# A change to a kernel

A Trainium2 kernel in Tile. Each change is traced through the code before it is run; then its result is given, and at the end why.

## The inputs

From the reference program:

~~~python
D_MODEL = 1024
BATCH = 1
SEQ = 512
DEPTH = 2
GRID_W = 64
CTX_LEN = 256
EPS = 1e-6
NA_HEAD_DIM = 64
NA_HEADS = D_MODEL // (2 * NA_HEAD_DIM)
NA_WIN_ROWS = 8
NA_WIN_COLS = 16
NA_W = NA_HEADS * NA_HEAD_DIM
GDN_HEAD_DIM = 128
GDN_HEADS = D_MODEL // (2 * GDN_HEAD_DIM)
GDN_W = GDN_HEADS * GDN_HEAD_DIM
GDN_CONV = 5
GDN_CHUNK = 64
EVEN_IN = 3 * NA_W + 4 * GDN_W + 4 * GDN_HEADS
EVEN_MIX = NA_W + GDN_W
MLA_V = 128
MLA_HEADS = D_MODEL // MLA_V
MLA_NOPE = 128
MLA_ROPE = 64
MLA_Q_RANK = 384
MLA_KV_RANK = 256
MLA_IN = MLA_Q_RANK + MLA_KV_RANK + MLA_ROPE
MLA_QBLOCK = 128
ROPE_THETA = 10000.0
PEER_KEYS = 128
PEER_EXPERTS = PEER_KEYS * PEER_KEYS
PEER_HEADS = 8
PEER_TOPK = 16
PEER_DKEY = 256
PEER_BLOCK = 128
N_EVEN = (DEPTH + 1) // 2
N_ODD = DEPTH // 2
kernel_name = 'hybrid_na_gdn_mla_peer_diffusion_trunk'
~~~

The reference program's inputs, by name, type and shape:

~~~text
x: float32 [1, 512, 1024]
c: float32 [1, 1024]
ctx: float32 [1, 256, 1024]
c_ctx: float32 [1024]
ada_w: float32 [2, 1024, 6144]
ada_b: float32 [2, 6144]
norm1_g: float32 [2, 1024]
norm2_g: float32 [2, 1024]
final_g: float32 [1024]
even_w_in: float32 [1, 1024, 3600]
even_conv_w: float32 [1, 5, 1536]
gdn_a_log: float32 [1, 2, 4]
gdn_dt_bias: float32 [1, 2, 4]
gdn_norm_g: float32 [1, 128]
na_rpb: float32 [1, 8, 15, 31]
even_w_out: float32 [1, 1024, 1024]
mla_w_in: float32 [1, 1024, 704]
mla_q_g: float32 [1, 384]
mla_kv_g: float32 [1, 256]
mla_w_uq: float32 [1, 384, 1536]
mla_w_ukv: float32 [1, 256, 2048]
mla_w_out: float32 [1, 1024, 1024]
peer_w_q: float32 [2, 1024, 2048]
peer_sub_keys: float32 [2, 8, 2, 128, 128]
peer_u: float32 [2, 16384, 1024]
peer_v: float32 [2, 16384, 1024]
~~~

## The kernel

This version passes the check below. Parts that the changes do not touch are left out, as marked.

~~~python
from contextlib import ExitStack, contextmanager
from itertools import chain, islice
import numpy as np
import concourse.bass as bass
import concourse.tile as tile
from concourse import mybir
F32 = mybir.dt.float32
BF16 = mybir.dt.bfloat16
I32 = mybir.dt.int32
F32R = mybir.dt.float32r
U32 = mybir.dt.uint32
AF = mybir.ActivationFunctionType
ALU = mybir.AluOpType
AX = mybir.AxisListType
PSUM = bass.MemoryType.PSUM
P = 128
D = 1024
KD = 8
NX = 512
# ... lines 20 to 22 left out
NLEV = 7
FILL = range(P - 20, P)
ND = 3
# ... lines 26 to 32 left out
class Trunk:
# ... lines 34 to 36 left out
        self.I = ins
# ... lines 38 to 45 left out
    def banks(self, name, rot, acc=0, side=0):
        with self.tc.tile_pool(name=name + "_ps", bufs=1, space=PSUM) as p:
            old, self.psum = getattr(self, "psum", None), (p, rot, acc, side)
            yield
            self.psum = old
    def ps(self, name):
        p, rot = self.psum[:2]
        return p.tile([P, 512], F32, tag="ps", name=name, bufs=rot)
    def acc(self, name):
        return self.psum[0].tile([P, 512], F32, tag="acc", name=name, bufs=self.psum[2])
    def side(self, name):
        return self.psum[0].tile([P, 512], F32, tag="side", name=name, bufs=self.psum[3])
    def mm(self, out, lhsT, rhs, start=True, stop=True):
        self.nc.tensor.matmul(out, lhsT, rhs, start=start, stop=stop)
    def tr(self, out, in_):
        self.nc.tensor.transpose(out, in_, self.ident)
# ... lines 62 to 86 left out
    def rsqrt(self, pool, a, n, name, mul=1.0):
        nc = self.nc
        v = pool.tile([P, n], F32, tag="rs_v", name=name + "_v")
        nc.vector.tensor_scalar(v, a, mul, EPS, op0=ALU.mult, op1=ALU.add)
        y = pool.tile([P, n], F32, tag="rs_y", name=name + "_y")
        nc.scalar.activation(y, v, AF.Sqrt)
        nc.vector.reciprocal(y, y)
        t = pool.tile([P, n], F32, tag="rs_t", name=name + "_t")
        nc.vector.tensor_mul(t, y, y)
        nc.vector.tensor_mul(t, t, v)
        nc.vector.tensor_scalar(t, t, -0.5, 1.5, op0=ALU.mult, op1=ALU.add)
        r = pool.tile([P, n], F32, tag="rs_r", name=name + "_r")
        nc.vector.tensor_mul(r, y, t)
        return r
# ... lines 101 to 121 left out
    def ada(self, pool, layer, groups, ps):
        nc = self.nc
        for g in groups:
            nm = f"{layer}{g}"
            acc = ps("ada_ps" + nm)
# ... lines 127 to 149 left out
    def ada_cols(self, layer):
        self.cols = self.rowpool.tile([P, 4, P], F32, tag="cols", name="cols")
        with self.tc.tile_pool(name=f"ac{layer}", bufs=1) as pool:
# ... lines 153 to 161 left out
    def bcast(self, pool, layer, g, half, s, name, tag, **kw):
        t = pool.tile([P, D], F32, tag=tag, name=name, **kw)
        for c in range(2):
            r = 64 * half + 32 * c + s
            self.nc.sync.dma_start(t[:, c * 512:(c + 1) * 512],
                                   self.rowd[layer][g][r:r + 1, :].to_broadcast([P, 512]))
        return t
    def ssq(self, pool, xs, nm):
        nc = self.nc
        s = pool.tile([P, len(xs)], F32, tag="ssq", name=nm + "_ssq")
        for i, x in enumerate(xs):
            j = pool.tile([P, x.shape[-1]], BF16, tag="sqj", name=nm + f"_sqj{i}")
            nc.scalar.activation(j, x, AF.Square, accum_out=s[:, i:i + 1])
        return s
    def norm1(self, xs, s, hT, nm):
        nc = self.nc
        n = len(xs)
        with self.tc.tile_pool(name=nm + "_n1", bufs=1, side="right") as tp:
            xs = self.load_x(tp, xs, nm + "_x")
# ... lines 181 to 194 left out
    def tokmaj(self, w, cols, hT, t, name, kt=KD):
# ... lines 196 to 212 left out
        for i, (s, w, _) in enumerate(parts):
# ... lines 214 to 227 left out
    def na(self, hT, n, s, yT, nm):
# ... lines 229 to 232 left out
        with ExitStack() as st:
# ... lines 234 to 237 left out
            kTs, vts, accs, prs, pTs, bias = {}, {}, {}, {}, {}, {}
# ... lines 239 to 262 left out
            def scores(hp, t, a):
                h = 2 * hp + a
                nq = nm + f"_{h}_{t}"
                q = qp2[hp % 2][:, a, t * P:(t + 1) * P]
                sp = self.ps(nq + "_s")
# ... lines 268 to 286 left out
            def values(hp, t):
                if t == 0:
                    accs[hp] = self.acc(nm + f"_pv{hp}")
                acc = accs[hp]
# ... lines 291 to 305 left out
            a4 = st.enter_context(self.tc.tile_pool(name=nm + "_na4", bufs=4, side="right"))
# ... lines 307 to 349 left out
        gc, ge, be = tl("_gc"), tl("_ge"), tl("_be")
# ... lines 351 to 369 left out
    def gdn_proj(self, hT, n, c1, w2, nm):
# ... lines 371 to 385 left out
        def conv(i):
# ... lines 387 to 404 left out
            for a in range(2):
                dst = cv[a] if kind == 2 else data[hp]["qT" if kind == 0 else "kT"][:, a, :]
# ... lines 407 to 410 left out
        def turn(i):
            hp, kind = items[i]
            for a in range(2):
                src, sq = cvs.pop((i, a))
                self.tick(src, 4)
                if kind < 2:
                    for t in range(nt):
                        o = t * 8 + kind * 4 + 2 * hp + a
                        self.mm(ss[:, o:o + 1], sq[:, t * P:(t + 1) * P], self.ones[:, 0:1])
                if kind > 0:
                    pt = self.ps(nm + f"_tt{i}{a}")
                    for t in range(nt):
                        self.tr(pt[:, t * P:(t + 1) * P], src[:, t * P:(t + 1) * P])
                    self.evac(data[hp]["kt" if kind == 1 else "vt"][:, :, a, :],
                              pt[:, :n].rearrange("p (t d) -> p t d", d=P))
        def gate(hp, w):
# ... lines 427 to 456 left out
    def gdn(self, data, G, n, s, yT, nm):
        with ExitStack() as st:
            c1 = st.enter_context(self.tc.tile_pool(name=nm + "_gc1", bufs=1, side="right"))
# ... lines 460 to 468 left out
    def gdn_stream(self, dat, G, n, s, hp, oa, c1, nm):
# ... lines 470 to 477 left out
        for step in range(nt):
# ... lines 479 to 482 left out
            first = s == 1 and step == 0
# ... lines 484 to 522 left out
            for lev in range(1, NLEV):
# ... lines 524 to 533 left out
                last = lev == NLEV - 1
# ... lines 535 to 541 left out
                else:
# ... lines 543 to 545 left out
                    for i, (d, a, h, ts) in enumerate(probs):
                        self.tr(px[:, sl(i)], X[:, d, a])
                    nc.scalar.copy(Y, V4(px))
            bv, bk, ke, qd = Bt, Pm, T, eR
            for d in range(2):
                t = tt[d]
                hs = slice(2 * hp, 2 * hp + 2)
# ... lines 553 to 556 left out
            yield
            if not first:
                wk = X
                pw = self.ps(na + "pw")
                for i, (d, a, h, ts) in enumerate(probs):
# ... lines 562 to 564 left out
            for i, (d, a, h, ts) in enumerate(probs):
                self.mm(pu[:, sl(i)], Y[:, d, a], bv[:, d, a], stop=first)
                if not first:
                    self.mm(pu[:, sl(i)], wk[:, d, a], S[:, d, a], start=False)
            u = A
            nc.scalar.copy(u, V4(pu))
            yield
            po = self.ps(na + "po")
            for i, (d, a, h, ts) in enumerate(probs):
                if not first:
                    self.mm(po[:, sl(i)], qd[:, d, a], S[:, d, a], stop=False)
                self.mm(po[:, sl(i)], PT[:, d, a], u[:, d, a], start=first)
            for d in range(2):
                src = V4(po)[:, d]
                if step < nt // 2:
                    nc.scalar.copy(oa[:, tt[d]], src)
                else:
                    nc.vector.tensor_add(oa[:, tt[d]], oa[:, tt[d]], src)
            if not (s == 0 and step == nt - 1):
                pS = self.ps(na + "pS")
                for i, (d, a, h, ts) in enumerate(probs):
                    self.mm(pS[:, sl(i)], ke[:, d, a], u[:, d, a])
                if first:
                    nc.vector.tensor_copy(S, V4(pS))
                else:
                    for i, (d, a, h, ts) in enumerate(probs):
                        nc.vector.scalar_tensor_tensor(S[:, d, a], S[:, d, a], G["be"][:, tt[d], d, h:h + 1],
                                                       pS[:, sl(i)], op0=ALU.mult, op1=ALU.add)
            yield
    def gdn_out(self, oa, gz, rq, n, hp, yT, c1, nm):
# ... lines 595 to 602 left out
        for _ in range(2):
            nc.vector.tensor_mul(S3(ss), S3(ss), rq)
        r = self.rsqrt(c1, ss, nt * 2, nm + "_on", 1.0 / (128 * 128))
        nc.vector.scalar_tensor_tensor(S3(r), S3(r), 128.0 ** -0.5, rq, op0=ALU.mult, op1=ALU.mult)
        for t in range(nt):
            for a in range(2):
                nc.vector.scalar_tensor_tensor(oa[:, t, a], oa[:, t, a], r[:, 2 * t + a:2 * t + a + 1],
                                               gz[:, t, a], op0=ALU.mult, op1=ALU.mult)
        for a in range(2):
            p = self.ps(nm + f"_oT{a}")
            for t in range(nt):
                self.tr(p[:, t * P:(t + 1) * P], oa[:, t, a])
            self.evac(yT[:, 4 + 2 * hp + a, :], p[:, :n])
    def out_proj(self, yT, w, layer, s, xs, dst, nm, xT, nd):
        nc = self.nc
# ... lines 618 to 626 stand in the diff
                                      .rearrange("(k p) n -> p k n", p=P))
# ... lines 628 to 654 stand in the diff
                for g in range(2):
                    p = self.ps(nm + f"_o{t}h2T{g}")
                    for kb in range(4):
                        self.tr(p[:, kb * P:(kb + 1) * P], h[:, (4 * g + kb) * P:(4 * g + kb + 1) * P])
                    d = lambda q: q[:, 4 * g:4 * g + 4, t * P:(t + 1) * P]
# ... lines 660 to 670 stand in the diff
        nt = len(xs)
        n = nt * P
        R = dict(bufs=1, side="right")
# ... lines 674 to 680 stand in the diff
                    hT = hp_.tile([P, KD, n], F32, name=nm + "_hT")
                    self.norm1(xs, s, hT, nm)
                    yield
                    yield from self.na(hT, n, s, yT, nm)
                    gd = gst.enter_context(tc.tile_pool(name=nm + "_gd", bufs=1))
                    with tc.tile_pool(name=nm + "_gp", bufs=4, side="right") as w2:
                        data, G = self.gdn_proj(hT, n, gd, w2, nm)
                self.gdn(data, G, n, s, yT, nm)
            xT = open_xT()
            out += xT
            self.out_proj(yT, self.I["even_w_out"], 0, s, xs, dst, nm, xT, nd)
    def odd_mixer(self, xs, cs, dst, open_xT, gathered):
        nc = self.nc
        w_in, w_uq, w_ukv = self.I["mla_w_in"], self.I["mla_w_uq"], self.I["mla_w_ukv"]
        scale = 192.0 ** -0.5
        NK = NX + NC_
        with ExitStack() as st:
# ... lines 698 to 704 stand in the diff
            pool = qst.enter_context(self.tc.tile_pool(name="mla", bufs=1, side="right"))
            kr = self.pair(pool, [P, NK], "kr", "kr")
            ckvT = self.pair(pool, [P, 2, NK], "ckvT", "ckvT")
            with ExitStack() as ist:
                ip, hc, hx, ht = [ist.enter_context(self.tc.tile_pool(name=q, bufs=1))
                                  for q in ("mla_in", "mla_hc", "mla_hx", "mla_ht")]
                i2 = ist.enter_context(self.tc.tile_pool(name="mla_in2", bufs=2))
                qg = ip.tile([P, 3], F32, name="qg")
                nc.sync.dma_start(qg, self.I["mla_qg"])
                nc.vector.tensor_scalar_mul(qg, qg, scale)
# ... lines 715 to 723 left out
                def rope(dst, src, cols, nme):
                    n = cols.stop - cols.start
# ... lines 726 to 728 left out
                    nc.vector.tensor_mul(t, p[:, :n], sin[:, cols])
                    nc.gpsimd.tensor_mul(src, src, cos[:, cols])
                    nc.vector.tensor_add(dst, src, t)
                qp = qst.enter_context(self.tc.tile_pool(name="mla_q", bufs=1, side="right"))
                qn = qp.tile([P, 8, NX], F32, name="qn")
                qr = qp.tile([P, 4, NX], F32, name="qr")
                hTx = hx.tile([P, KD, ND * P], F32, name="m_hTx")
                def part(s, hp, nt, off, hT):
# ... lines 737 to 741 left out
                    for lo, w_ in segs:
                        wt = self.load_w(w_in, lo, w_, nm + f"_wi{lo}")
                        for t in range(nt):
                            p = self.tokmaj(wt, w_, hT, t, nm + f"_pi{lo}_{t}")
# ... lines 746 to 748 left out
                    yield
                    qo = off - NC_
                    cols = slice(qo, qo + n)
                    jobs = [(384, 640, 2, ckvT, kvg, off)]
                    if not s:
                        jobs.append((0, 384, 3, cqT, qg, qo))
                    for lo, hi, nb, dstT, gain, o in jobs:
                        r = self.rsqrt(hp, self.ssq(hp, [q[:, lo - f0:hi - f0] for q in p_sb], nm + f"_r{lo}"), nt,
# ... lines 757 to 760 left out
                    for t in range(nt):
                        kk = i2.tile([P, 2, 64], F32, tag="krt", name=nm + f"_krt{t}", bufs=3)
                        nc.vector.tensor_copy(kk, p_sb[t][:, 640 - f0:704 - f0].unsqueeze(1).to_broadcast([P, 2, 64]))
                        kks.append(kk)
                    yield
                    p = self.ps(nm + "_krp")
                    for t in range(nt):
                        self.tr(p[:, t * P:(t + 1) * P], kks[t].rearrange("p a b -> p (a b)"))
# ... lines 769 to 773 left out
                    for lo, hi, nb, dstT, gain, o in jobs:
                        for b in range(nb):
                            p = self.ps(nm + f"_cT{lo}_{b}")
# ... lines 777 to 788 left out
                    for c in range(2):
                        wt = self.load_w(w_uq, 1024 + c * 256, 256, nm + f"_wuqr{c}", kt=3)
# ... lines 791 to 799 left out
                    for c in range(4):
                        wt = self.load_w(w_uq, c * 256, 256, nm + f"_wuq{c}", kt=3)
# ... lines 802 to 807 left out
                nxt = lambda g: next(g, None)
# ... lines 809 to 818 left out
                self.drain()
# ... lines 820 to 828 left out
            with self.tc.tile_pool(name="mla_at", bufs=2) as ap, self.tc.tile_pool(name="mla_a4", bufs=3) as a4:
                kns, vts, accs, prs, pTs, ws, qns, qrs = [{} for _ in range(8)]
# ... lines 831 to 858 left out
                def scores(h, t):
                    nq = f"mq{h}_{t}"
# ... lines 861 to 904 left out
            xT = open_xT()
            self.out_proj(yT, self.I["mla_w_out"], 1, 0, xs, dst, "m", xT, ND)
        return xT
    def peer_route(self, layer, nm, xT, nd, fill=None, beside=iter(())):
        nc = self.nc
        n = xT[0].shape[-1]
        nt = n // P
        res = []
        xh, xl = xT
        with ExitStack() as st:
            pool = st.enter_context(self.tc.tile_pool(name=nm + "_pr", bufs=1))
            p2 = st.enter_context(self.tc.tile_pool(name=nm + "_pr2", bufs=2))
# ... lines 917 to 919 left out
            gate = [pool.tile([P, 8, 16], F32, name=nm + f"_gate{t}") for t in range(nt)]
            order = list(range(nd, nt)) + list(range(nd))
            c1 = st.enter_context(self.tc.tile_pool(name=nm + "_prc", bufs=1))
            c2 = st.enter_context(self.tc.tile_pool(name=nm + "_prc2", bufs=2))
            def half(t, g):
                hs = slice(4 * g, 4 * g + 4)
                return self.combine(c1, c2, V[t], Iu[t], ex[t], gate[t], hs, nm + f"_c{t}{g}")
            with ExitStack() as qst:
                w3 = qst.enter_context(self.tc.tile_pool(name=nm + "_prw", bufs=2))
                if fill:
                    fill()
                q2 = qst.enter_context(self.tc.tile_pool(name=nm + "_prq", bufs=2))
                def query(fg):
                    sk = q2.tile([P, 4, P], F32, tag="sk", name=nm + f"_sk{fg}")
                    nc.sync.dma_start(sk, self.I["peer_sk"][layer, :, fg * 4:fg * 4 + 4, :])
                    qy = q2.tile([P, 4, n], F32, tag="qy", name=nm + f"_qy{fg}")
                    for j in range(4):
                        f = fg * 4 + j
                        raw, wh, wl = [w3.tile([P, KD, P], dt, tag=tag, name=nm + f"_{tag}{f}")
                                       for tag, dt in (("wq", F32), ("wqh", F32R), ("wql", F32R))]
                        nc.sync.dma_start(raw, self.I[f"peer_w_q{layer}"][:, f * P:(f + 1) * P]
                                          .rearrange("(k p) n -> p k n", p=P))
                        nc.scalar.copy(wh, raw)
                        self.pump(nc.gpsimd.tensor_sub(wl, raw, wh), 0)
                        p = self.ps(nm + f"_qy{fg}{j}")
                        for k in range(KD):
                            self.mm(p[:, :n], wh[:, k, :], xh[:, k, :], start=(k == 0), stop=False)
                            self.mm(p[:, :n], wh[:, k, :], xl[:, k, :], start=False, stop=False)
                            self.mm(p[:, :n], wl[:, k, :], xh[:, k, :], start=False, stop=(k == KD - 1))
                        nc.scalar.copy(qy[:, j, :], p[:, :n])
                        aside(1)
                    return qy, sk
                def choose(fg, qy, sk):
                    for t in order:
                        p = self.ps(nm + f"_s{fg}_{t}")
                        for j in range(4):
                            self.mm(p[:, j * P:(j + 1) * P], qy[:, j, t * P:(t + 1) * P], sk[:, j, :])
                        sc = q2.tile([P, 4, P], F32, tag="sc", name=nm + f"_sc{fg}_{t}", bufs=4)
                        nc.scalar.copy(sc, p.rearrange("p (j k) -> p j k", k=P))
# ... lines 959 to 962 left out
                first = []
                def aside(k):
                    while k and first:
                        if next(first[0], 0) == 0:
                            first.pop(0)
                        else:
                            k -= 1
                for fg in range(4):
# ... lines 971 to 973 left out
                    if fg == 1:
                        first += [half(t, 0) for t in order]
                aside(1 << 20)
            def chosen(t):
                yield from half(t, 1)
                e, gt = [q.rearrange("p h k -> p (h k)") for q in (ex[t][:, 0], ex[t][:, 1])], \
                    gate[t].rearrange("p h k -> p (h k)")
                if t >= nd:
                    idx = self.ipool.tile([P, P], I32, tag="idx", name=nm + f"_idx{t}", bufs=2)
# ... lines 983 to 989 stand in the diff
                        self.tr(p[:, q * P:(q + 1) * P], src)
                    picks[t] = c2.tile([P, 3, P], F32, tag="picks", name=nm + f"_picks{t}")
                    nc.vector.tensor_copy(picks[t], p[:, :3 * P].rearrange("p (q t) -> p q t", t=P))
                yield
            picks = {}
            if not nd:
                weave(chain(*[chosen(t) for t in order]), beside)
                return res
            with self.tc.tile_pool(name=nm + "_pg", bufs=2) as g2:
                for t in order[:nt - nd + 1]:
                    weave(chosen(t))
                for t in range(nd):
                    weave(self.peer_gates(g2, picks, t, nm), *([chosen(t + 1)] if t + 1 < nd else []))
        return res
# ... lines 1004 to 1011 left out
    def combine(self, pool, p2, V, Iu, ex, gate, hs, nm):
# ... lines 1013 to 1026 left out
        for h in range(n):
            self.top16(p2, comb[:, h, :], ct[:, h, :], ci[:, h, :], 112, nm + f"_{h}")
            yield
        gt = gate[:, hs]
# ... lines 1031 to 1036 left out
        u = lambda tag, dt=I32: pool.tile([P, n * 16], dt, tag=tag, name=nm + tag)
        c = ci.rearrange("p h k -> p (h k)").bitcast(I32)
# ... lines 1039 to 1044 left out
        nc.vector.tensor_scalar(jm, c, 64, 12, op0=ALU.is_lt, op1=ALU.mult)
# ... lines 1046 to 1048 left out
        If = pool.tile([P, 2 * n, 16], BF16, tag="If", name=nm + "_If")
# ... lines 1050 to 1052 left out
        for q, sel in ((0, isel), (1, jsel)):
# ... lines 1054 to 1057 left out
            yield
# ... lines 1059 to 1061 left out
            yield
    def peer_gather(self, xs, dst, routes, s, layer, nm):
        self.queue.append(self.gather_slots(xs, dst, routes, s, layer, nm))
    def pump(self, anchor, k):
# ... lines 1066 to 1068 left out
        self.owed -= k
        while k and self.queue:
            if next(self.queue[0], None) is None:
                self.queue.pop(0)
            else:
                k -= 1
    def drain(self):
        self.pump(None, 1 << 20)
    def gather_slots(self, xs, dst, routes, s, layer, nm):
        nc, tc = self.nc, self.tc
        U, Vt = self.I[f"peer_u{layer}"], self.I[f"peer_v{layer}"]
        gp = self.gpool
        later = lambda: tc.high_priority(offset=-LATER)
# ... lines 1082 to 1088 stand in the diff
                    self.after(d, self.anchor)
            wait.append((r, use))
            if len(wait) > lag:
                finish(d)
        def finish(d=None):
# ... lines 1094 to 1133 stand in the diff
        self.tc.add_manual_dep(ins.ins, first.ins.name,
                               mybir.DependencyInfo(mybir.DependencyClass.NoSync, mybir.DependencyReason.DATA),
                               reason="pace")
    def tick(self, src, k):
        if not self.queue:
            return
        t = self.gpool.tile([P, 1], F32, tag="tick", name="tick", bufs=2)
        self.pump(self.nc.gpsimd.tensor_copy(t, src[:, 0:1]), k)
    def peer_gates(self, pool, picks, t, nm):
        nc = self.nc
# ... lines 1144 to 1149 left out
        for g in range(4):
            go = pool.tile([P, P, 32], F32, tag="go", name=nm + f"_go{t}{g}")
            for q in range(8):
                t0 = g * 32 + q * 4
                ts = slice(t0, t0 + 4)
                nq = nm + f"{t}_{t0}"
                i2 = pool.tile([P, 4, P], F32, tag="i2", name=nq + "_i2", bufs=4)
                nc.vector.tensor_tensor(i2, pk[:, 1, ts].unsqueeze(2).to_broadcast([P, 4, P]),
                                        self.iota.unsqueeze(1).to_broadcast([P, 4, P]), op=ALU.is_equal)
                o1 = pool.tile([P, P, 4], BF16, tag="o1", name=nq + "_o1", bufs=4)
                nc.vector.tensor_tensor(o1, self.iotam, pb[:, ts].unsqueeze(1).to_broadcast([P, P, 4]),
                                        op=ALU.is_equal)
                i1 = pool.tile([P, 4, P], F32, tag="i1", name=nq + "_i1", bufs=4)
# ... lines 1163 to 1167 left out
                p = self.side(nq + "_pg")
                for e in range(4):
                    self.mm(p[:, e * P:(e + 1) * P], i2[:, e, :], i1[:, e, :])
                nc.scalar.copy(go[:, :, q * 4:q * 4 + 4], p.rearrange("p (e i) -> p i e", e=4))
                if q % 2:
                    yield
            nc.sync.dma_start(self.gdram[4 * t + g], go)
    def expert_scores(self, pool, b, xT, layer, nm, ps):
        nc = self.nc
        n = ND * P
        ur = pool.tile([P, D], F32, tag="ur", name=nm + f"_ur{b}")
        nc.sync.dma_start(ur, self.I[f"peer_uT{layer}"][b])
        uh = pool.tile([P, KD, P], F32R, tag="uh", name=nm + f"_uh{b}")
        ul = pool.tile([P, KD, P], F32R, tag="ul", name=nm + f"_ul{b}")
        uv = ur.rearrange("p (k e) -> p k e", e=P)
        nc.scalar.copy(uh, uv)
        anchor = nc.gpsimd.tensor_sub(ul, uv, uh)
        def go():
            sp = ps(nm + f"_sp{b}")
            for k in range(KD):
                self.mm(sp[:, :n], uh[:, k, :], xT[0][:, k, :n], start=(k == 0), stop=False)
                self.mm(sp[:, :n], uh[:, k, :], xT[1][:, k, :n], start=False, stop=False)
                self.mm(sp[:, :n], ul[:, k, :], xT[0][:, k, :n], start=False, stop=(k == KD - 1))
            ge = pool.tile([P, n], F32, tag="ge", name=nm + f"_ge{b}")
            nc.scalar.activation(ge, sp[:, :n], AF.Gelu)
            return ge
        return go, anchor
    def peer_dense(self, xs, xT, up, layer, nm, done):
        nc = self.nc
        n = ND * P
        with ExitStack() as st:
            r3 = st.enter_context(self.tc.tile_pool(name=nm + "_dr", bufs=2))
            acc = [[self.acc(nm + f"_acc{t}{h}") for h in range(2)] for t in range(ND)]
            gbs = {}
            def load(b):
                if b in FILL:
                    ge = r3.tile([P, n], F32, tag="gel", name=nm + f"_gel{b}")
                    nc.sync.dma_start(ge, self.gedram[FILL.index(b)])
                    go = lambda: ge
                else:
                    go, anchor = self.expert_scores(up, b, xT, layer, nm, self.ps)
                vr = r3.tile([P, D], F32, tag="vr", name=nm + f"_vr{b}")
                nc.sync.dma_start(vr, self.I[f"peer_v{layer}"][b * P:(b + 1) * P, :])
                if b % 4 == 0:
                    gb = r3.tile([P, 4 * ND, 4, 32], F32, tag="gb", name=nm + f"_gb{b}")
                    nc.sync.dma_start(gb, self.gdram[:, :, b:b + 4, :].rearrange("g p i t -> p g i t"))
                    gbs[b // 4] = gb
                vh = r3.tile([P, D], F32R, tag="vh", name=nm + f"_vh{b}", bufs=3)
                vl = r3.tile([P, D], F32R, tag="vl", name=nm + f"_vl{b}", bufs=3)
                nc.scalar.copy(vh, vr)
# ... lines 1218 to 1221 left out
                self.pump(anchor, self.rate[layer] if b not in FILL else 2)
                return go, vh, vl
            def gated(b, ge):
# ... lines 1225 to 1229 left out
                nc.scalar.copy(ah, a)
                nc.vector.tensor_sub(al, a, ah)
                return ah, al
            def apply(b, ah, al, vh, vl):
                f, l = b == 0, b == P - 1
                for t in range(ND):
                    ts = slice(t * P, (t + 1) * P)
                    for h in range(2):
                        hs = slice(h * 512, (h + 1) * 512)
                        self.mm(acc[t][h], ah[:, ts], vh[:, hs], start=f, stop=False)
                        self.mm(acc[t][h], ah[:, ts], vl[:, hs], start=False, stop=False)
                        self.mm(acc[t][h], al[:, ts], vh[:, hs], start=False, stop=l)
# ... lines 1242 to 1251 left out
            if layer:
                self.drain()
            with self.tc.tile_pool(name=nm + "_dg", bufs=1) as tp:
                g2 = self.bcast(tp, layer, 2, 1, 0, nm + "_dg2", "g2")
                for t in range(ND):
                    x = tp.tile([P, D], F32, tag="x", name=nm + f"_dx{t}", bufs=3)
                    nc.sync.dma_start(x, xs[t])
                    for h in range(2):
                        hs = slice(h * 512, (h + 1) * 512)
                        y = tp.tile([P, 512], F32, tag="y", name=nm + f"_dy{t}{h}", bufs=2)
# ... lines 1262 to 1268 stand in the diff
                with self.tc.high_priority(offset=-LATER // 2):
# ... lines 1270 to 1277 stand in the diff
    def build(self):
        nc, tc, I = self.nc, self.tc, self.I
        with ExitStack() as st:
            self.cpool = st.enter_context(tc.tile_pool(name="const", bufs=1))
            self.rowpool = st.enter_context(tc.tile_pool(name="rows", bufs=1))
            dpool = st.enter_context(tc.tile_pool(name="dram", bufs=1, space=bass.MemoryType.DRAM))
            self.gdram = dpool.tile([4 * ND, P, P, 32], F32, name="gdram")
            self.rowd = [[dpool.tile([P, 512], F32, name=f"row{l}{g}") for g in range(3)] for l in range(2)]
            self.ipool = st.enter_context(tc.tile_pool(name="gath", bufs=1, side="right"))
            self.gedram = dpool.tile([len(FILL), P, ND * P], F32, name="gedram")
# ... lines 1288 to 1290 left out
            c1, c2 = self.stream("c1", 2), self.stream("c2", 2)
            x1, x2, x3, x4 = [self.stream(f"x{j}", 4) for j in range(1, 5)]
            x0, y0 = ExitStack(), ExitStack()
            with ExitStack() as l0:
                e = l0.enter_context(tc.tile_pool(name="even", bufs=1, side="right"))
# ... lines 1296 to 1309 left out
                def opener(st, name, n, first=lambda: None):
                    def f():
                        first()
                        p = st.enter_context(tc.tile_pool(name=name, bufs=1))
                        return [p.tile([P, KD, n], F32R, name=name + str(j)) for j in range(2)]
                    return f
                with ExitStack() as cst:
                    with self.banks("cm", 5, 2, 1):
                        ast = ExitStack()
                        ap = ast.enter_context(tc.tile_pool(name="ada", bufs=1))
                        weave(self.ada(ap, 0, (0,), self.ps))
                        self.ada_cols(0)
                        self.aside += [self.ada(ap, 0, (1, 2), self.side), self.ada(ap, 1, (0, 1, 2), self.side)]
                        xT = []
                        weave(self.even_mixer(src[0], c1, 1, "c", opener(cst, "cp_xT", NC_, ast.close), 0, xT))
                    self.dump("c_mix", c1[0])
                    xT0 = xT
                    xT = []
# ... lines 1328 to 1341 stand in the diff
            with self.banks("om", 6, 2):
                xT = self.odd_mixer(x2, c2, x3, opener(y0, "yp_xT", NX), rows.close)
            self.dump("x_mla", x3[0])
            fg = {}
            def last(pool, t, x):
                if t in (0, ND):
                    fg[0] = pool.tile([P, D], F32, name=f"fg{t}")
                    nc.sync.dma_start(fg[0], I["final_g"])
                r = self.rsqrt(pool, self.ssq(pool, [x], f"fin{t}"), 1, f"fin{t}", 1.0 / D)
                o = pool.tile([P, D], F32, tag="o", name=f"o{t}", bufs=2)
# ... lines 1352 to 1358 stand in the diff
                    x = p3.tile([P, D], F32, tag="x", name=f"fx{t}")
                    nc.sync.dma_start(x, x4[t])
                    last(p3, t, x)
def constants():
    i, j = np.arange(P)[:, None], np.arange(P)[None, :]
    f = np.float32
    cum = np.stack([i <= j, i >= j], 1).astype(f)
    end = np.stack([i > j, i < j], 1).astype(f)
    neg = np.where(np.stack([i >= j, i <= j], 1), 0.0, NEG).astype(f)
    lev = []
    for l in range(NLEV):
        b = 1 << l
        lower = (i // (2 * b) == j // (2 * b)) & (i % (2 * b) >= b) & (j % (2 * b) < b)
        lev.append(np.stack([lower.T, lower], 1))
# ... lines 1373 to 1395 left out
def layouts(i):
# ... lines 1397 to 1400 left out
    cc = np.zeros((P, KD, 32), f)
    cc[:, :, 0] = a["c"][0].reshape(KD, P).T
    cc[:, :, 1] = a["c_ctx"].reshape(KD, P).T
# ... lines 1404 to 1455 left out
~~~

## The check

Each version is built for the chip and then run in the instruction-level simulator with its race detector on. The run must end, and the outputs must be finite and agree with the reference within bounds. A version can fail by a data race, a semaphore race, a deadlock, NaN or inf, wrong values, a read of memory that it has not written, or a refusal by the build. The simulator fills memory that was never written with NaN and refuses most reads of bytes that still belong to an earlier tile. Tile gives a tile its slot at its first write; tiles of one tag take their slots in the order in which the code first writes them, while other ready work may be reordered; a deadlock over slots is found when the kernel is built. The race detector takes semaphore waits and drains, with what follows from them, as order. Queue order serves between TensorE's matmuls and transposes, except in the row-tile case below; on another engine it does not order a compute instruction's write after an earlier compute instruction's read, whatever the distance. It also counts as data races, when nothing orders them, two engines on one PSUM bank and 32-partition quadrant, reads included; two matmuls from different row tiles of one tiling mode into one bank and quadrant; and two Pool instructions in which different Q7 cores both read or both write the same 16 partitions, the cores being counted from each operand's start partition. A wait on an engine's compute instruction covers its earlier compute instructions. Most reads of SBUF or PSUM bytes last written under another tensor's name are refused, padding included.

## Change 1, to the kernel above

~~~diff
--- before.py
+++ after.py
@@ -618,9 +618,9 @@
         xh, xl = xT
         self.h2 = []
         with self.tc.tile_pool(name=nm + "_op", bufs=2, side="right") as tp:
-            wt = {}
-            for kh in range(2):
-                for c in range(2):
+            wt, x = {}, {}
+            for c in range(2):
+                for kh in range(2):
                     q = self.wpool.tile([P, KD, 256], F32, tag="w", name=nm + f"_wo{kh}{c}")
                     wt[kh, c] = q.rearrange("p k n -> p (k n)").rearrange("p (k n) -> p k n", n=512)
                     nc.sync.dma_start(wt[kh, c], w[kh * 512:(kh + 1) * 512, c * 512:(c + 1) * 512]
@@ -628,27 +628,29 @@
             g1 = self.bcast(tp, layer, 1, 0, s, nm + "_g1", "g1", bufs=1)
             G2 = self.bcast(tp, layer, 2, 0, s, nm + "_G2", "G2", bufs=1)
             SH2 = self.bcast(tp, layer, 1, 1, s, nm + "_SH2", "SH2", bufs=1)
-            def project(t):
+            def project(t, c):
                 nq = nm + f"_o{t}"
-                x = tp.tile([P, D], F32, tag="opx", name=nq + "x", bufs=3)
-                nc.sync.dma_start(x, xs[t])
-                for c in range(2):
-                    cs = slice(c * 512, (c + 1) * 512)
-                    p = self.ps(nq + f"p{c}")
-                    for k in range(KD):
-                        self.mm(p, yT[:, k, t * P:(t + 1) * P], wt[k // 4, c][:, k % 4, :],
-                                start=(k == 0), stop=(k == KD - 1))
-                    tmp = tp.tile([P, 512], F32, tag="optmp", name=nq + f"t{c}")
-                    nc.vector.tensor_mul(tmp, p, g1[:, cs])
-                    nc.gpsimd.tensor_add(x[:, cs], x[:, cs], tmp)
-                nc.sync.dma_start(dst[t], x)
-                r = self.rsqrt(tp, self.ssq(tp, [x], nq), 1, nq, 1.0 / D)
+                if c == 0:
+                    x[t] = tp.tile([P, D], F32, tag="opx", name=nq + "x", bufs=len(xs))
+                    nc.sync.dma_start(x[t], xs[t])
+                cs = slice(c * 512, (c + 1) * 512)
+                p = self.ps(nq + f"p{c}")
+                for k in range(KD):
+                    self.mm(p, yT[:, k, t * P:(t + 1) * P], wt[k // 4, c][:, k % 4, :],
+                            start=(k == 0), stop=(k == KD - 1))
+                tmp = tp.tile([P, 512], F32, tag="optmp", name=nq + f"t{c}")
+                nc.vector.tensor_mul(tmp, p, g1[:, cs])
+                nc.gpsimd.tensor_add(x[t][:, cs], x[t][:, cs], tmp)
+            def norm(t):
+                nq = nm + f"_o{t}"
+                nc.sync.dma_start(dst[t], x[t])
+                r = self.rsqrt(tp, self.ssq(tp, [x[t]], nq), 1, nq, 1.0 / D)
                 if t < nd:
                     h = tp.tile([P, D], F32, tag="h", name=nq + "h")
                 else:
                     h = self.ipool.tile([P, D], F32, tag="h2", name=nq + "h2", bufs=2)
                     self.h2.append(h)
-                nc.vector.scalar_tensor_tensor(h, x, r, G2, op0=ALU.mult, op1=ALU.mult)
+                nc.vector.scalar_tensor_tensor(h, x[t], r, G2, op0=ALU.mult, op1=ALU.mult)
                 nc.gpsimd.tensor_add(h, h, SH2)
                 return h
             def turn(t, h):
@@ -660,11 +662,14 @@
                     pv = p.rearrange("p (k t) -> p k t", t=P)
                     nc.scalar.copy(d(xh), pv)
                     nc.vector.tensor_sub(d(xl), pv, d(xh))
-            h = project(0)
-            for t in range(1, len(xs)):
-                nxt = project(t)
-                turn(t - 1, h)
-                h = nxt
+            for t in range(len(xs)):
+                project(t, 0)
+            h = None
+            for t in range(len(xs)):
+                project(t, 1)
+                if h is not None:
+                    turn(t - 1, h)
+                h = norm(t)
             turn(len(xs) - 1, h)
     def even_mixer(self, xs, dst, s, nm, open_xT, nd, out):
         tc = self.tc
@@ -674,7 +679,7 @@
         with ExitStack() as st:
             yp = st.enter_context(tc.tile_pool(name=nm + "_y", **R))
             yT = yp.tile([P, KD, n], F32, name=nm + "_yT")
-            self.wpool = st.enter_context(tc.tile_pool(name=nm + "_w", bufs=4, side="right"))
+            self.wpool = st.enter_context(tc.tile_pool(name=nm + "_w", bufs=4 if s else 3, side="right"))
             with ExitStack() as gst:
                 with ExitStack() as hst:
                     hp_ = hst.enter_context(tc.tile_pool(name=nm + "_h", **R))
@@ -698,7 +703,7 @@
             mc = st.enter_context(self.tc.tile_pool(name="mla_c", bufs=1, side="right"))
             hTc = mc.tile([P, KD, NC_], F32, name="m_hTc")
             self.norm1(cs, 1, hTc, "mc")
-            self.wpool = st.enter_context(self.tc.tile_pool(name="mla_w", bufs=4, side="right"))
+            self.wpool = st.enter_context(self.tc.tile_pool(name="mla_w", bufs=3, side="right"))
             yp = st.enter_context(self.tc.tile_pool(name="mla_y", bufs=1, side="right"))
             yT = yp.tile([P, 8, NX], F32, name="yT1")
             qst = st.enter_context(ExitStack())
@@ -983,7 +988,15 @@
                     nc.vector.scalar_tensor_tensor(idx, e[0], 128.0, e[1], op0=ALU.mult, op1=ALU.add)
                     gk = self.ipool.tile([P, P], F32, tag="gate", name=nm + f"_gk{t}", bufs=2)
                     nc.gpsimd.tensor_copy(gk, gt)
-                    res.append((self.h2[t - nd], idx, gk))
+                    idxT = None
+                    if not nd:
+                        f = c2.tile([P, P], F32, tag="idxf", name=nm + f"_idxf{t}")
+                        nc.vector.tensor_copy(f, idx)
+                        p = self.ps(nm + f"_idxT{t}")
+                        self.tr(p[:, :P], f)
+                        idxT = self.ipool.tile([P, P], I32, tag="idxT", name=nm + f"_idxT{t}", bufs=2)
+                        nc.vector.tensor_copy(idxT, p[:, :P])
+                    res.append((self.h2[t - nd], idx, gk, idxT))
                 else:
                     p = self.ps(nm + f"_pk{t}")
                     for q, src in enumerate((*e, gt)):
@@ -1082,7 +1095,7 @@
         lag, wait = 4, []
         def row(tab, idx, j, name, use):
             with later():
-                r = gp.tile([P, D], F32, tag="row", name=name, bufs=6)
+                r = gp.tile([P, D], F32, tag="row", name=name, bufs=7)
                 d = nc.gpsimd.indirect_dma_start(out=r, out_offset=None, in_=tab,
                                                  in_offset=bass.IndirectOffsetOnAxis(ap=idx[:, j:j + 1], axis=0))
                 if self.anchor is not None:
@@ -1094,40 +1107,94 @@
             r, use = wait.pop(0)
             with later():
                 i = use(r)
-                if d is not None:
+                if d is not None and i is not None:
                     self.after(i, d)
+        def store(t, acc, name):
+            g2 = self.bcast(gp, layer, 2, 1, s, name + "g2", "row", bufs=7)
+            x = gp.tile([P, D], F32, tag="row", name=name + "x", bufs=7)
+            nc.sync.dma_start(x, xs[t])
+            for c, a in enumerate(acc):
+                cs = slice(c * 512, (c + 1) * 512)
+                nc.vector.tensor_mul(g2[:, cs], a, g2[:, cs])
+                nc.vector.tensor_add(x[:, cs], x[:, cs], g2[:, cs])
+            nc.sync.dma_start(dst[t], x)
         def u_use(h2, act, j, t):
             def use(u):
                 junk = gp.tile([P, D], BF16, tag="junk", name=nm + f"_jk{t}_{j}")
                 return nc.vector.scalar_tensor_tensor(junk, u, 1.0, h2, op0=ALU.mult, op1=ALU.mult,
                                                       accum_out=act[:, j:j + 1])
             return use
+        def weights(act, gate):
+            nc.scalar.activation(act, act, AF.Gelu)
+            nc.vector.tensor_mul(act, act, gate)
         def v_use(act, gate, acc, j, t):
             def use(v):
                 if j == 0:
-                    nc.scalar.activation(act, act, AF.Gelu)
-                    nc.vector.tensor_mul(act, act, gate)
+                    weights(act, gate)
                     i = nc.vector.tensor_scalar_mul(acc, v, act[:, 0:1])
                 else:
                     i = nc.vector.scalar_tensor_tensor(acc, v, act[:, j:j + 1], acc, op0=ALU.mult, op1=ALU.add)
                 if j == P - 1:
-                    g2 = self.bcast(gp, layer, 2, 1, s, nm + f"_g2{t}", "row", bufs=6)
-                    nc.vector.tensor_mul(acc, acc, g2)
-                    x = gp.tile([P, D], F32, tag="row", name=nm + f"_gx{t}", bufs=6)
-                    nc.sync.dma_start(x, xs[t])
-                    nc.vector.tensor_add(acc, x, acc)
-                    nc.sync.dma_start(dst[t], acc)
+                    store(t, [acc[:, 0:512], acc[:, 512:]], nm + f"_s{t}")
                 return i
             return use
-        for t, (h2, idx, gate) in enumerate(routes):
-            act = gp.tile([P, P], F32, tag="act", name=nm + f"_act{t}", bufs=2)
+        def token_use(act, gate, r, g, t):
+            def use(v):
+                bank = lambda q: self.vps.tile([P, 512], F32, tag="v", name=nm + f"_{q}{t}", bufs=2)
+                if r == g == 0:
+                    weights(act, gate)
+                    p = bank("at")
+                    self.tr(p[:, :P], act)
+                    aT[t] = gp.tile([P, 4, 32], F32, tag="aT", name=nm + f"_aT{t}")
+                    nc.scalar.copy(aT[t], p[:, :P].rearrange("p (g r) -> p g r", r=32))
+                    accs[t] = [bank(f"va{c}") for c in range(2)]
+                rows.append(v)
+                if g < 3:
+                    return None
+                w = cols[r % len(cols)]
+                first = nc.gpsimd.tensor_copy(w[:, :, 31], aT[t][:, :, r])
+                for c in range(2):
+                    for q, v in enumerate(rows):
+                        nc.tensor.matmul(accs[t][c][32 * q:32 * q + 32, :], w[:, q, 31 - r:63 - r],
+                                         v[:, c * 512:(c + 1) * 512], start=(r == 0), stop=(r == 31))
+                rows.clear()
+                if r == 31:
+                    store(t, accs[t], nm + f"_s{t}")
+                return first
+            return use
+        def of_u(t):
+            h2, idx = routes[t][:2]
             for j in range(P):
-                row(U, idx, j, nm + f"_u{t}_{j}", u_use(h2, act, j, t))
+                row(U, idx, j, nm + f"_u{t}_{j}", u_use(h2, acts[t], j, t))
                 yield True
-            acc = gp.tile([P, D], F32, tag="acc", name=nm + f"_acc{t}")
+        def of_v(t):
+            _, idx, gate, idxT = routes[t]
+            if idxT is None:
+                acc = gp.tile([P, D], F32, tag="acc", name=nm + f"_acc{t}")
             for j in range(P):
-                row(Vt, idx, j, nm + f"_v{t}_{j}", v_use(act, gate, acc, j, t))
+                if idxT is None:
+                    row(Vt, idx, j, nm + f"_v{t}_{j}", v_use(acts[t], gate, acc, j, t))
+                else:
+                    r, g = j // 4, j % 4
+                    row(Vt, idxT, 32 * g + r, nm + f"_v{t}_{j}", token_use(acts[t], gate, r, g, t))
                 yield True
+        acts = [gp.tile([P, P], F32, tag="act", name=nm + f"_act{t}", bufs=2) for t in range(len(routes))]
+        if routes[0][3] is None:
+            for t in range(len(routes)):
+                yield from of_u(t)
+                yield from of_v(t)
+        else:
+            aT, accs, rows = {}, {}, []
+            cols = [gp.tile([P, 4, 63], F32, name=nm + f"_cols{q}") for q in range(3)]
+            for q in cols:
+                nc.gpsimd.memset(q, 0.0)
+            yield from of_u(0)
+            for t in range(1, len(routes)):
+                a, b = of_v(t - 1), of_u(t)
+                for _ in range(P // 4):
+                    yield from islice(a, 4)
+                    yield from islice(b, 4)
+            yield from of_v(len(routes) - 1)
         while wait:
             finish()
     def after(self, ins, first):
@@ -1262,7 +1329,7 @@
                         nc.vector.tensor_mul(y, acc[t][h], g2[:, hs])
                         nc.vector.tensor_add(x[:, hs], x[:, hs], y)
                     done(tp, t, x)
-    def peer_x(self, xs, dst, xT, layer, nm, done):
+    def peer_x(self, xs, dst, xT, layer, nm, done, vst):
         with ExitStack() as st:
             up = st.enter_context(self.tc.tile_pool(name=nm + "_du", bufs=2))
             def fill():
@@ -1270,8 +1337,11 @@
                     for i, b in enumerate(FILL):
                         go, _ = self.expert_scores(up, b, xT, layer, nm, self.acc)
                         self.nc.scalar.dma_start(self.gedram[i], go())
-            with self.banks(nm + "r", 4, 2, 2):
+            with self.banks(nm + "r", *((3,1,2) if vst else (4, 2, 2))):
                 r = self.peer_route(layer, nm, xT, ND, fill=fill)
+            self.drain()
+            if vst:
+                vst.close()
             with self.banks(nm + "d", 2, 6):
                 self.peer_gather(xs[ND:], dst[ND:], r, 0, layer, nm)
                 self.peer_dense(xs[:ND], xT, up, layer, nm, done)
@@ -1328,14 +1398,15 @@
                     mixer = self.even_mixer(src[1], x1, 0, "x", opener(x0, "xp_xT", NX), ND, xT)
                     with self.banks("cr", 8):
                         r = self.peer_route(0, "cp", xT0, 0, beside=islice(mixer, 3))
-                rows = ExitStack()
+                rows, vst = ExitStack(), ExitStack()
+                self.vps = vst.enter_context(tc.tile_pool(name="vps", bufs=1, space=PSUM))
                 self.gpool = rows.enter_context(tc.tile_pool(name="rows0", bufs=1))
                 self.peer_gather(c1, c2, r, 1, 0, "cp")
-                with self.banks("xm", 6, 2):
+                with self.banks("xm", 5, 1):
                     weave(mixer)
                     self.ada_cols(1)
                 self.dump("x_mix", x1[0])
-            self.peer_x(x1, x2, xT, 0, "xp", lambda _, t, x: nc.sync.dma_start(x2[t], x))
+            self.peer_x(x1, x2, xT, 0, "xp", lambda _, t, x: nc.sync.dma_start(x2[t], x), vst)
             x0.close()
             self.dump("c_l0", c2[0])
             self.dump("x_l0", x2[0])
@@ -1352,7 +1423,7 @@
                 nc.vector.scalar_tensor_tensor(o, x, r, fg[0], op0=ALU.mult, op1=ALU.mult)
                 nc.sync.dma_start(self.out[t * P:(t + 1) * P, :], o)
             self.gpool = y0.enter_context(tc.tile_pool(name="rows1", bufs=1))
-            self.peer_x(x3, x4, xT, 1, "yp", last)
+            self.peer_x(x3, x4, xT, 1, "yp", last, None)
             y0.close()
             with tc.tile_pool(name="fin3", bufs=1) as p3:
                 for t in range(ND, 4):
~~~

### Trace

1. Hunks in order.
 - `out_proj`: `wt` is loaded column half first, `x` becomes a dict, and `opx` gets `bufs=len(xs)`. `project(t, c)` runs for all t at c=0, then at c=1, with `norm` split off.
 - `even_mixer` and `odd_mixer`: the tag "w" drops from 4 slots to 3 (the context mixer keeps 4).
 - `peer_route`: for `nd == 0`, a transposed index `idxT` goes through one PSUM bank, and `res` becomes a 4-tuple.
 - `gather_slots`: "row" goes from 6 to 7 slots. `store`, `weights`, `token_use`, `of_u`, `of_v`, the `cols` tiles and the `self.vps` banks (tag "v", 2) are new.
 - `peer_x`: banks are (3,1,2) when `vst` is given, with an added `drain()` and `vst.close()`.
 - `build`: `vps` is opened, and "xm" goes from (6,2) to (5,1).

2. `out_proj` with three "w" slots. Four tiles are written in the order (0,0), (1,0), (0,1), (1,1). Can the fourth get a slot? It needs (0,0) released, whose readers are the c=0 matmuls of t=0..3. Those need `yT`, (0,0), (1,0) and one PSUM bank each. That is four banks of a rotation of 5 (xm) or 6 (om), so even if the evacuations wait for `g1`, all four groups can run. None of them reads (0,1) or (1,1). The slot comes free.

3. `opx`. For four tiles, `x[0]..x[3]` are all live across the c=0 pass and `bufs=4` holds them. `x[t][:, cs]` is loaded whole at c=0 before either add. In the second loop `project(t, 1)` precedes `norm(t)`, so both halves are added before the store to `dst[t]`. `turn(t - 1, h)` uses the h of `norm(t - 1)`. With two "h" slots, at most one earlier h is live. This closes.

4. PSUM totals. "xm": 5 + 1 + `vps` 2 = 8. "xpr": 3 + 1 + 2 + 2 = 8. "xpd" after `vst.close()`: 2 + 6 = 8. Layer 1 has no `vps`: 4+2+2 = 8. `fill` uses `self.acc` with one bank, written and read block by block, so it rotates. Eight banks is the limit and none exceeds it.

5. `idxT`. `idx` is int32, copied to fp32 `f`. Values stay below 16384, so they are exact. The transpose goes to PSUM and VectorE copies it to int32 in SBUF. Column 32g+r then holds the 128 expert numbers of token 32g+r, one per partition. The unpacking `routes[t][:2]` and `_, idx, gate, idxT` fits the 4-tuple.

6. `token_use` arithmetic. `w[:, :, 31]` gets `aT[:, :, r]` and the other 62 columns are 0 from the memset. The window `31 - r:63 - r` is 32 wide. For r=0 it is 31..62 and column 31 is window column 0; for r=15 it is 16..47, position 15; for r=31 it is 0..31, position 31. So output row 32q + r receives the weighted sum over experts of token 32q + r, and the other rows add 0. The values are right.

7. Accumulation flags. Each q writes partitions 32q..32q+31 of a bank, `start` at r=0. The Trainium skill's PSUM page says a first matmul clears bits in its bank and the quadrants it writes. The four q are four quadrants, so none clears another's bits. All use K=128, so there is no row-tile conflict. Reuse of `cols` every third r is a tracked write after read.

8. Tag "v", 2 banks. The order is `at`, `va0`, `va1`. `va1` needs `at` released by the ScalarE copy, which is emitted before it. For t=1, `at` is first written after `store(0)` was emitted, and `va0` is read there. No cycle.

9. Tag "row", 7 slots. `row` does: allocate r, DMA `d`, `wait.append((r, use))`, `if len(wait) > lag: finish(d)`, with `lag, wait = 4, []`. So before DMA number n there are four waiting tiles, n-4..n-1. After the append, tile n-4 is popped and used, with `self.after(i, d)`.
 For u rows alone, 4 waiting + 1 new = 5 live, under 7.

10. Does `token_use` hold more? It does `rows.append(v)` and `if g < 3: return None`, so a popped tile has no reader emitted until the g=3 one is popped. The context routes number two (256 tokens), so after `of_u(0)` the loop takes four from a, then four from b. The first trip gives v0 v1 v2 v3 u0 u1 u2 u3. Pops:
 - DMA u0 issued: pops v0, held 1.
 - DMA u1: pops v1, held 2.
 - DMA u2: pops v2, held 3.
 - DMA u3: before it, held v0 v1 v2, waiting v3 u0 u1 u2. That is 7 tiles with no final reader, and u3 is the eighth.

11. Can u3 obtain a slot from a reader that goes ahead of it? The readers of v0..v3 are the matmuls emitted when v3 is popped, in `finish(d)` with d the DMA of u3. They read `w`, written by `first = nc.gpsimd.tensor_copy(w[:, :, 31], ...)`. `first` is returned as i and `self.after(i, d)` runs, since both are not None. `after` records the manual dependency of `ins` upon `first`, the same use as `self.after(d, self.anchor)` for pacing. So the copy may only be ordered after DMA u3.
 Chain: DMA u3 needs a slot; the slot needs the matmuls on v0..v3; these need the copy into `w`; the copy needs DMA u3.

12. Is another of the seven free earlier? u0 is used when popped by the next `row` call, with `self.after(i, d)` on a still later "row" DMA, and tiles of one tag are first written in code order. That also waits for u3, as do u1 and u2. Earlier u rows of `of_u(0)` are already released and counted out. Nothing breaks the cycle, and it is a fixed count rather than a matter of timing.

13. Would the `store` allocations have fitted? At r=31 the four matmul pairs are emitted, then 4 waiting + `g2` + `x` = 6 of 7. That place closes.

14. Weighing. The projection reorder, PSUM totals, transposed index and quadrant accumulation hold. The row ring needs eight tiles at the first full group while it has seven, and the pacing edge forbids the release from coming first. The forecast is a deadlock over slots, found when the kernel is built, before any value is computed.

Verdict before the run: it deadlocks (chance of passing: 5 in 100).

### Result

The version deadlocked.

~~~text
DeadlockException: Deadlock detected!
Tile cp_u1_3_5881 (needed by I-5884, InstDMACopy from kernel.py::1099) is waiting for a slot of tag 'row' of pool 'rows0' (bufs=7); all of that tag's slots are held by cp_u1_0_5832, cp_u1_1_5844, cp_u1_2_5848, cp_v0_0_5767, cp_v0_1_5773, cp_v0_2_5820, cp_v0_3_5826.
Tile xp_gb8_15130 (needed by I-15131, InstDMACopy from kernel.py::1280) is waiting for a slot of tag 'gb' of pool 'xp_dr' (bufs=2); all of that tag's slots are held by xp_gb0_14503, xp_gb4_14804.
Tile xp_gel110_22823 (needed by I-22824, InstDMACopy from kernel.py::1272) is waiting for a slot of tag 'gel' of pool 'xp_dr' (bufs=2); all of that tag's slots are held by xp_gel108_22757, xp_gel109_22791.
Tile xp_vh3_14723 (needed by I-14725, InstTensorCopy from kernel.py::1284) is waiting for a slot of tag 'vh' of pool 'xp_dr' (bufs=3); all of that tag's slots are held by xp_vh0_14505, xp_vh1_14563, xp_vh2_14642.
Tile xp_vr5_14885 (needed by I-14886, InstDMACopy from kernel.py::1277) is waiting for a slot of tag 'vr' of pool 'xp_dr' (bufs=2); all of that tag's slots are held by xp_vr3_14721, xp_vr4_14802.
Tile xp_uh2_14636 (needed by I-14638, InstTensorCopy from kernel.py::1250) is waiting for a slot of tag 'uh' of pool 'xp_du' (bufs=2); all of that tag's slots are held by xp_uh0_14497, xp_uh1_14557.
Tile xp_ur4_14796 (needed by I-14797, InstDMACopy from kernel.py::1246) is waiting for a slot of tag 'ur' of pool 'xp_du' (bufs=2); all of that tag's slots are held by xp_ur2_14634, xp_ur3_14715.
If the tiles on a line above must be live at the same time, raise bufs= for their tag or give some of them another tag.
  line 1523, in kernel: with tile.TileContext(nc) as tc:
~~~

## Trying a fix

Steps 10 and 11 found this: the message's `cp_v0_0` to `cp_v0_3` and `cp_u1_0` to `cp_u1_2` fill tag 'row' (bufs=7), and `cp_u1_3` is the eighth. With seven slots and the pacing edge kept, lag plus three held rows plus one new row must fit into seven; `lag` 3 does so without more SBUF.

~~~diff
--- before.py
+++ after.py
@@ -1093,5 +1093,5 @@
         gp = self.gpool
         later = lambda: tc.high_priority(offset=-LATER)
-        lag, wait = 4, []
+        lag, wait = 3, []
         def row(tab, idx, j, name, use):
             with later():
~~~

The DMA of `cp_u1_2` now pops `cp_v0_3`: three held rows, three waiting and one new make seven, so the copy into `w` may follow that DMA and the matmuls release four rows before `cp_u1_3`. `store` needs two slots beside three waiting rows. The `xp_` lines should be consequences of the stall. No space is added. The risk is a fault the deadlock hid: the new column-tile matmuls. Chance of passing: 72 in 100.

The patched version passed the check.

The run confirms the patch: it cures the cycle, and no fault hidden behind the deadlock shows in the check; it was not run on a chip. The seven slots now leave none spare. The patch gives up one row of lookahead in every gather, although those whose `idxT` is None collect no rows and needed no cut. No run tested the single hunks of the change alone.

## Why change 1 failed

A tile's slot is free only after its last reader, and a DMA that needs the slot must not be ordered before that reader. `finish(d)` puts the instruction that `use` returns after the newest DMA; in `token_use` this is the copy into `w`, on which the matmuls that read the rows wait. So all rows live at that moment, collected, waiting and new, must fit in `bufs`. Before the change each popped row got its own reader at once, so the gathered rows needed five slots, and four waiting rows with `g2` and the loaded `x` took all six of `bufs=6`.

On a chip. The build stops while the instructions are being ordered, so no program exists and nothing reaches a chip.

The trace in hindsight. The forecast was right. Steps 10 and 11 decided it: the count of seven and the edge that closes the cycle both hold. The name of `after` and its parameter `first` give the direction of the edge, and the deadlock bears it out. The patched version settles that seven slots suffice with a lag of 3, and it passes with the reordered projection, the PSUM totals and the quadrant accumulation of steps 2 to 8 in place.

To carry over. When a ring's consumer starts to collect several tiles before any reader is emitted, check whether a pacing edge or another dependency puts the releasing reader behind a DMA into the ring. If it does, count collected plus waiting plus new tiles at that DMA against `bufs`. Without such an edge the reader may be ordered first and release its slots, so that sum need not fit.
